# A change to a kernel

A Trainium2 kernel in Tile. Each change is traced through the code before it is run; then its result is given, and at the end why.

## The inputs

From the reference program:

~~~python
D_MODEL = 1024
BATCH = 1
SEQ = 256
DEPTH = 2
N_A_LAYERS = DEPTH // 2
N_B_LAYERS = DEPTH - N_A_LAYERS
LRU_WIDTH = 1280
LRU_BLOCK = 256
LRU_HEADS = LRU_WIDTH // LRU_BLOCK
CONV_WIDTH = 4
LRU_C = 8.0
N_HEADS = 8
N_KV_HEADS = 4
HEAD_DIM = 128
KV_GROUP = N_HEADS // N_KV_HEADS
MOBA_BLOCK = 256
MOBA_TOPK = 3
Q_CHUNK = 16
REL_BUCKETS = 32
REL_MAX_DIST = 128
D_FF = -(-8 * D_MODEL // (3 * 256)) * 256
RMS_EPS = 1e-6
NEG_INF = -1e30
PLE_DIM = 256
D_MIX = D_MODEL
MLA_HEADS = 8
MLA_NOPE = 64
MLA_ROPE = 32
MLA_V = 64
Q_LORA = 256
KV_LORA = 128
DIL_HEADS = 8
DIL_HEAD_DIM = 64
DIL_CONFIGS = ((128, 1), (512, 4), (2048, 16))
D_FF_2 = 2816
MACARON = 0.5
ROPE_THETA = 10000.0
EPS = 1e-6
Q_BLOCK = 128
NEG = -1e30
N_NORMS = 8
MLA_WIDTH = MLA_HEADS * MLA_V
DIL_WIDTH = DIL_HEADS * DIL_HEAD_DIM
N_IN = Q_LORA + KV_LORA + MLA_ROPE + 3 * DIL_WIDTH
_drawn_inputs = setup_inputs
def setup_inputs(seed=0):
    out = dict(first_inputs(seed))
    for name, value in second_inputs(seed + 1).items():
        if name != "x":
            out[name + "_2"] = value
    return out
def setup_inputs(seed=0):
    import zlib
    import numpy as np
    out = dict(_drawn_inputs(seed))
    spreads = {}
    factors = {'norm_mix': 8.0,
     'norm_ffn': 6.23,
     'lru_b_gates': 8.0,
     'kv_mod_b': 3.214,
     'kv_norm': 8.0,
     'rel_bias': 3.537,
     'q_norm_2': 8.0,
     'kv_norm_2': 4.403,
     'group_out_norm_2': 3.312}
    for name, (base, spread) in spreads.items():
        noise = np.random.default_rng([zlib.crc32(name.encode()), seed]).standard_normal(out[name].shape)
        drawn = base * np.exp(spread * noise) if base else spread * noise
        out[name] = __import__('jax').numpy.asarray(drawn.astype(out[name].dtype))
    for name, factor in factors.items():
        out[name] = (out[name] * factor).astype(out[name].dtype)
    return out
~~~

## The kernel

This version passes the check below. Parts that the changes do not touch are left out, as marked.

~~~python
import math
from bisect import insort
from contextlib import ExitStack
import numpy as np
import concourse.bass as bass
import concourse.bacc as bacc
import concourse.tile as tile
from concourse import mybir
from concourse.bass_utils import run_bass_kernel_spmd
FT = mybir.dt.float32
FR = mybir.dt.float32r
I32 = mybir.dt.int32
AF = mybir.ActivationFunctionType
OP = mybir.AluOpType
AX = mybir.AxisListType
P = 128
T = 256
D = 1024
KD = 8
# ... lines 20 to 23 left out
CH = 16
EPS = 1e-6
MASKED = -1e30
GRP = 6
def rows(a, k, cols):
    return a[k * P:(k + 1) * P, cols]
def span(n):
    return slice(n * P, (n + 1) * P)
class Phase:
    def __init__(self, kind, order, src, nk):
        self.kind, self.order, self.src, self.nk = kind, order, src, nk
        self.base = None
def dense(nu, nk, src, first=GRP):
# ... lines 37 to 41 left out
    return dense(nu, nk, src, first=0)
def moving(nk, src, units=1, width=4):
    return Phase("V", [(n * width + u, k) for n in range(units) for k in range(nk) for u in range(width)], src, nk)
# ... lines 45 to 65 left out
def gate_up(g, u, i):
    def src(a, n, k):
        j, c = divmod(n, 8)
        m = j * 4 + c % (4 if j < 5 else 2)
        return rows(a[u if c >= (4 if j < 5 else 2) else g][i], k, span(m))
    return moving(KD, src, 11)
def plan():
    ph = {}
    ph["lx"] = Phase("T", [(u, k) for k in range(4) for u in range(KL)]
                     + [(u, k) for v in range(0, KL, 2) for k in range(4, KD) for u in (v, v + 1)],
                     lambda a, u, k: rows(a["lru_w_in"][0], k, span(KL + u)), KD)
    ph["lg"] = Phase("T", [(h * 4 + u, k) for h in range(5) for u in range(4) for k in range(2)],
                     lambda a, n, k: rows(a["lru_w_gates"][0, n // 4], k, span(n % 4)), 2)
# ... lines 79 to 90 stand in the diff
        ph[f"b{l}gu0"] = gate_up("ffn_gate_2", "ffn_up_2", (l, 0))
        ph[f"b{l}dn0"] = moving(KF, lambda a, u, k, l=l: rows(a["ffn_down_2"][l, 0], k, span(u)), 1, 8)
        ph[f"b{l}vd"] = moving(KD, lambda a, u, k, l=l: rows(a["w_in_2"][l], k, slice(C2 + 1024 + u * P, C2 + 1152 + u * P)))
        ph[f"b{l}za"] = dense(6, KD, lambda a, u, k, l=l: rows(a["w_in_2"][l], k, z_cols(u)))
        ph[f"b{l}zb"] = inner(6, KD, lambda a, u, k, l=l: rows(a["w_in_2"][l], k, z_cols(6 + u)))
        ph[f"b{l}kn"] = inner(4, 1, lambda a, u, k, l=l: rows(a["w_kv_up_2"][l], k, kn_cols(u)))
        ph[f"b{l}vm"] = moving(1, lambda a, u, k, l=l: rows(a["w_kv_up_2"][l], k, v_cols(u)))
        ph[f"b{l}q"] = inner(8, 2, lambda a, u, k, l=l: rows(a["w_q_up_2"][l], k, q_cols(u)))
        ph[f"b{l}o"] = moving(8, lambda a, u, k, l=l: rows(a["w_out_2"][l], (k + 4) % 8, span(u)), 1, 8)
        ph[f"b{l}gu1"] = gate_up("ffn_gate_2", "ffn_up_2", (l, 1))
# ... lines 101 to 111 left out
def stream(a):
    out = np.zeros((NCH, P, CH, P), np.float32)
    for p in PLAN.values():
        for j, (u, k) in enumerate(p.order):
            c, b = divmod(p.base + j, CH)
            out[c, :, b, :] = p.src(a, u, k)
    return out.reshape(NCH, P, CH * P)
MODS = [("m", 0, 1), ("m", 0, 0), ("m", 0, 2), ("m", 0, 4), ("m", 0, 3), ("m", 0, 5),
        ("kv", 0, 0), ("kv", 0, 1),
        ("m", 1, 1), ("m", 1, 0), ("m", 1, 2), ("m", 1, 4), ("m", 1, 3), ("m", 1, 5)]
# ... lines 122 to 130 stand in the diff
def mod_stream(a):
    out = []
    for v, i in MOD_PART:
        kind, l, j = MODS[v]
# ... lines 135 to 142 stand in the diff
    return np.ascontiguousarray(np.concatenate(out))
def vec_list(a):
    return [("nm", a["norm_mix"]), ("nf", a["norm_ffn"]), ("kn", a["kv_norm"]), ("fn", a["final_norm"]),
            ("cw", a["lru_conv_w"]), ("cb", a["lru_conv_b"]), ("bg", a["lru_b_gates"]), ("lam", a["lru_lambda"]),
            ("c", a["c"]), ("mb", a["mod_b"]), ("kmb", a["kv_mod_b"]), ("ng", a["norm_gains_2"]),
            ("qn", a["q_norm_2"]), ("kvn", a["kv_norm_2"]), ("go", a["group_out_norm_2"])]
VEC_SIZES = [("nm", 16), ("nf", 16), ("kn", 8), ("fn", 8), ("cw", 40), ("cb", 10), ("bg", 20), ("lam", 10),
             ("c", 8), ("mb", 96), ("kmb", 16), ("ng", 128), ("qn", 4), ("kvn", 2), ("go", 16), ("cst", 16)]
# ... lines 151 to 198 left out
        self.real = None
        self.users = 0
        self.free_at = 0.0
class View:
    def __init__(self, mem, base, dims, off, part, dtype, chain):
        self.mem, self.base, self.dims, self.off = mem, base, dims, off
        self.part, self.dtype, self.chain = part, dtype, chain
# ... lines 206 to 210 left out
        part, off, dims = self.part, self.off, []
# ... lines 212 to 228 left out
    def bitcast(self, dt):
        return View(self.mem, self.base, self.dims, self.off, self.part, dt, self.chain + [("bitcast", dt)])
    def split(self, n):
        (size, st), = self.dims
        return View(self.mem, self.base, [(size // n, st * n), (n, st)], self.off, self.part, self.dtype,
                    self.chain + [("split", n)])
# ... lines 235 to 238 left out
    def flat(self):
        n = self.dims[0][0] * self.dims[1][0]
        return View(self.mem, self.base, [(n, 1)], self.off, self.part, self.dtype, self.chain + [("flat", None)])
    def to_broadcast(self, shape):
        v = View(self.mem, self.base, self.dims, self.off, self.part, self.dtype, self.chain + [("bc", shape)])
        v.dims = [(n, st if st and m == n else (st if m == n else 0)) for (m, st), n in zip(self.dims, shape[1:])]
        return v
    def region(self):
        return self.part[0], self.part[1], self.off, self.off + sum((n - 1) * st for n, st in self.dims) + 1
    def real(self):
        a = self.base(self.mem)
        for kind, x in self.chain:
            if kind == "idx":
                a = a[x]
            elif kind == "bitcast":
                a = a.bitcast(x)
            elif kind == "split":
                a = a.rearrange("p (a b) -> p a b", b=x)
            elif kind == "split_last":
                a = a.rearrange("p a (b c) -> p a b c", c=x)
            elif kind == "flat":
                a = a.rearrange("p a b -> p (a b)")
            else:
                a = a.to_broadcast(x)
        return a
# ... lines 264 to 283 left out
class Recorder:
# ... lines 285 to 294 left out
    def fixed(self, real, shape, dtype):
        m = Mem()
        m.real = real
        return self.view(m, lambda mem: mem.real, shape, dtype)
# ... lines 299 to 317 left out
    def add(self, eng, fn, writes, reads, cost, lat, after=None):
        o = Op()
        o.eng, o.fn, o.cost, o.lat = eng, fn, cost, lat
        o.seq, o.first, o.lead, o.table = len(self.ops), False, 1e9, None
# ... lines 322 to 349 left out
    def latest(self):
# ... lines 351 to 356 left out
        for o in reversed(self.ops):
            end = big
            for s in o.succ:
                lag = 0.0 if s.eng == o.eng == "tensor" else o.lat
                end = min(end, s.late - lag)
            for m in o.mems:
                f = first.get((m.tag, m.seq + len(self.slots[m.tag]) - 1))
                if f is not None and f.seq > o.seq:
                    end = min(end, f.late - o.lat)
            if o.eng == "tensor":
                if nxt is not None:
                    end = min(end, nxt.late)
                nxt = o
            o.late = -1e6 if o.first else end - o.cost
    def order(self):
# ... lines 372 to 378 left out
        pending = engines
# ... lines 380 to 392 left out
        def start_of(o, e):
# ... lines 394 to 402 left out
            for tag, ms in need.items():
                slots = self.slots[tag]
                _, done, first = self.count[tag]
# ... lines 406 to 411 left out
        total = len(self.ops)
# ... lines 413 to 416 left out
        table = {"exp", "sigmoid", "sqrt", "sin"}
        while total:
            best = None
            for e, lst in pending.items():
                tmin, cand = None, []
                for o in lst[:48]:
                    if o.late > reached + (min(lead, o.lead) if lead < 1e6 else lead):
                        continue
# ... lines 425 to 432 stand in the diff
                if tmin is None:
                    continue
                for t, o in cand:
                    if t <= tmin + 0.05:
                        break
                if best is None or t < best[0]:
                    best = (t, e, o)
            if best is None and lead < 1e6:
                lead = 1e9
                continue
            lead = self.LEAD
            if best is None:
# ... lines 445 to 455 stand in the diff
                o.end = t + clock.take(t, o.cost)
            free[e] = o.end
            if e == "tensor":
                reached = max(reached, o.late)
            if o.epoch is not None:
                left[o.epoch] -= 1
                now[2] = max(now[2], o.end + o.lat)
                while now[0] < len(self.epochs) and left[now[0]] == 0:
                    for tag, make in self.late_slots if now[0] == 0 else ():
                        self.slots[tag].append((now[2], len(self.slots[tag]) + 100, make))
# ... lines 466 to 492 left out
    def keep_busy(self, out, clock, a, b):
        bank = [s for s in self.slots["bank"] if s[0] <= a]
# ... lines 495 to 509 left out
TABLE_LOAD = 1.28
# ... lines 511 to 537 left out
class Engine:
    def __init__(self, rec, name):
        self.rec, self.name = rec, name
    def __getattr__(self, method):
        rec, name = self.rec, self.name
        def call(*args, after=None, slow=0.0, share=1, lead=1e9, **kw):
# ... lines 544 to 547 left out
            if method == "dma_start":
# ... lines 549 to 552 left out
                cost, lat = (0.1, 3.0) if name == "scalar" else (0.1 + n * 4 / 355e3, 2.5)
                lat += slow
            else:
                cost, lat = cost_of(name, method, out, reads, kw)
                cost /= share
            def fn():
                real = lambda v: v.real() if isinstance(v, View) else v
# ... lines 560 to 574 left out
class Halved:
# ... lines 576 to 578 left out
        return self.t[:, t, part, k * P:(k + 1) * P]
    def moved(self, k, part):
        return self.t[:, :, part, k * P:(k + 1) * P]
    def shape(self, ps):
# ... lines 583 to 588 stand in the diff
    def run(self, stop=None):
        with ExitStack() as ctx:
            self.memory(ctx)
            self.body()
# ... lines 593 to 596 left out
    def memory(self, ctx):
        tc, rec = self.tc, self.nc
        self.keep = ctx.enter_context(tc.tile_pool(name="keep", bufs=1))
        psum = ctx.enter_context(tc.tile_pool(name="psum", bufs=1, space=bass.MemoryType.PSUM))
        dram = ctx.enter_context(tc.tile_pool(name="dram", bufs=1, space=bass.MemoryType.DRAM))
        for tag, n, shape, dt, reserve in (("raw", 4, [P, CH * P], FT, None), ("whi", 5, [P, CH * P // 2], FR, None),
                                           ("wlo", 5, [P, CH * P // 2], FR, None), ("xhl", 1, [P, 2, 2, D], FR, None),
                                           ("sm", 32, [P, KL], FT, 2), ("n", 11, [P, 512], FT, 2),
                                           ("rb", 1, [P, T], FT, None), ("acc", 4, [P, T], FT, None),
                                           ("macc", 3, [P, D], FT, None)):
            rec.slot_tag(tag, [self.keep.tile(shape, dt, name=f"{tag}{i}") for i in range(n)], reserve)
# ... lines 608 to 613 stand in the diff
        self.opened = e
        pools, tc = self.pools, self.tc
        if e:
            self.part.close()
        self.part = pools.enter_context(ExitStack())
        pool = self.part.enter_context(tc.tile_pool(name=f"part{e}", bufs=1))
        for i, (m, shape, dt) in enumerate(self.nc.epochs[e]):
            m.real = pool.tile(shape, dt, name=f"part{e}_{i}")
    def const(self, shape, name, dt=FT):
        return self.nc.fixed(self.keep.tile(shape, dt, name=name), shape, dt)
# ... lines 624 to 627 left out
    def bank(self):
        return self.nc.slot("bank", [P, 512], FT)
    def tmp(self):
        return self.wide(T)
    def wide(self, n=512):
        return self.nc.slot("n", [P, 512], FT)[:, :n]
    def row(self):
        return self.nc.slot("macc", [P, D], FT)
# ... lines 636 to 641 left out
    def vec(self, name, i, n=1):
        o = VOFF[name] + i
        return self.vecs[:, o:o + n]
    def xn(self, t, h):
        return self.x[:, t, h * 512:(h + 1) * 512]
    def later(self, d, fn, mem=None, t=None, ks=()):
        self.pending.append((self.pe + d, fn, mem, t, ks))
    def run_due(self):
        due = [p for p in self.pending if p[0] <= self.pe]
        self.pending = [p for p in self.pending if p[0] > self.pe]
        for p in due:
            p[1]()
# ... lines 654 to 656 left out
        self.pending = [p for p in self.pending if not hit(p)]
# ... lines 658 to 673 left out
    def split(self, c):
        nc = self.nc
        while self.n_split <= min(c, 2 * NCH - 1):
            i = self.n_split
            self.prefetch(i // 2)
            n = CH * P // 2
            r = self.raw[i // 2][:, (i % 2) * n:(i % 2 + 1) * n]
            h, l = nc.slot("whi", [P, n], FR), nc.slot("wlo", [P, n], FR)
            step = n // 2 if self.fine else n
            for a in range(0, n, step):
                b = slice(a, a + step)
                nc.scalar.activation(h[:, b], r[:, b], AF.Copy)
                nc.vector.tensor_sub(l[:, b], r[:, b], h[:, b].bitcast(FT))
            self.w[i] = (h, l)
            self.n_split += 1
# ... lines 689 to 694 left out
    def mod(self, kind, l, j):
        v = MODS.index((kind, l, j))
        while any(w == v for w, _ in JOBS[self.n_job:]) or (self.job is not None and JOBS[self.n_job - 1][0] == v):
            for _ in self.job or self.start_job():
                pass
            self.job = None
        return self.mod_rows[v] if v in MOD_ROW else self.mods[:, v * 8:(v + 1) * 8]
    def start_job(self):
        v, i = JOBS[self.n_job]
# ... lines 704 to 710 stand in the diff
        self.nc.sync.dma_start(r, self.ins["wm"][MOD_PART[v, i] + part], slow=slow)
        return r
    def mod_col(self, v):
        nc = self.nc
        m = self.small(KD)
        for part in range(4):
            raw = self.mod_raw(v, 0, part, 0.0)
            for s in range(2):
                k = part * 2 + s
                w = raw[:, s * D:(s + 1) * D]
                nc.vector.tensor_tensor_reduce(w, w, self.crow, 1.0, 0.0, op0=OP.mult, op1=OP.add,
                                               accum_out=m[:, k:k + 1])
# ... lines 723 to 760 stand in the diff
            self.nc.tensor.matmul(ps[32 * s:32 * s + 32], self.cs[:, k:k + 1].to_broadcast([P, 32]),
                                  raw[:, s * 512:(s + 1) * 512], start=(part == 0), stop=(part == 1))
    def mod_pe(self, v, i):
# ... lines 764 to 785 stand in the diff
        m = self.small(4)
        nc.vector.tensor_reduce(m, pt.split(P)[:, :, ::32], axis=AX.X, op=OP.add)
        self.mod_done(v, m, 4 * i, 4)
    def mod_done(self, v, sums, o, n):
        nc = self.nc
        kind, l, j = MODS[v]
        b = self.vec("kmb", j * 8 + o, n) if kind == "kv" else self.vec("mb", l * 48 + j * 8 + o, n)
        m = self.mods[:, v * 8 + o:v * 8 + o + n]
        nc.vector.tensor_add(m, sums, b)
# ... lines 795 to 800 stand in the diff
        return g
    def mm3(self, ps, w, x, k, start, stop, shared=False):
        (wh, wl), mm = w, self.nc.tensor.matmul
        ps = x.shape(ps)
        kw = {"skip_group_check": True} if shared else {}
        mm(ps, wh, x.moved(k, 0), start=start, stop=False, **kw)
        mm(ps, wh, x.moved(k, 1), start=False, stop=False, **kw)
        mm(ps, wl, x.moved(k, 0), start=False, stop=stop, **kw)
        self.pe += 0.36
        self.run_due()
    def units(self, name, x, evict, each=1):
        for _ in self.steps(name, x, evict, each=each):
# ... lines 813 to 819 stand in the diff
            if u not in ps:
                b = u - u % each
                first = b not in ps
                ps[u] = self.bank() if first else ps[b][:, T:]
                seen[u] = 0
# ... lines 825 to 833 stand in the diff
        nk = p.nk
        cut = 0 if tail is None else nk - tail
        order = [(k, t, h) for k in range(cut) for t in range(2) for h in range(halves)]
        order += [(k, t, h) for t in range(2) for h in range(halves) for k in range(cut, nk)]
        ps, w = {}, {}
        mm = self.nc.tensor.matmul
        for k, t, h in order:
            if (k, h) not in w:
                w[k, h] = self.block(p.base + ((unit * nk + k) * halves + h) * 4, 4)
            if (t, h) not in ps:
                ps[t, h] = self.bank()
# ... lines 845 to 847 left out
            mm(o, x.held(at(k), t, 0), wl, start=False, stop=False)
            mm(o, x.held(at(k), t, 1), wh, start=False, stop=(k == nk - 1))
            self.pe += 0.68
# ... lines 851 to 858 stand in the diff
            self.nc.tensor.transpose(xt[:, j * P:(j + 1) * P], src[:, j * P:(j + 1) * P], self.ident)
        return xt
    def spread(self, t, xt, outs, k0, by_scalar=False):
        nc = self.nc
# ... lines 863 to 889 stand in the diff
        nc = self.nc
        if first:
            nc.scalar.activation(acc, src, AF.Square)
        else:
            s = self.tmp()
            nc.scalar.activation(s, src, AF.Square)
            nc.vector.tensor_add(acc, acc, s)
    def squares(self, n):
        acc = (self.acc_tile(), self.acc_tile()) if n > 1 else (self.acc_tile(),)
        def add(k, src):
            if k == n - 1:
                self.sumsq(acc[-1], src, True)
            else:
                self.sumsq(acc[0], src, k == 0)
# ... lines 904 to 907 left out
        ps = self.bank()
        m = self.small(2 * n)
        first = None
        for i, (acc, f) in enumerate(accs):
# ... lines 912 to 917 left out
        for i, (acc, f) in enumerate(accs):
# ... lines 919 to 929 left out
    def rstd(self, ss, f, eps=EPS):
        nc = self.nc
        c, m, r = self.small(1), self.small(1), self.small(1)
        if isinstance(eps, View):
            nc.vector.scalar_tensor_tensor(c, ss[:, 0:1], f, eps, op0=OP.mult, op1=OP.add)
        else:
            nc.vector.tensor_scalar(c, ss[:, 0:1], f, eps, op0=OP.mult, op1=OP.add)
        nc.vector.scalar_tensor_tensor(m, ss[:, 1:2], f, c, op0=OP.mult, op1=OP.add)
        nc.gpsimd.tensor_tensor(r, m, self.mhalf[:, :1], op=OP.pow)
        return r, m
    def square(self, src, ss, h):
        self.nc.scalar.activation(self.wide(src.shape[1]), src, AF.Square, accum_out=ss[:, h:h + 1])
# ... lines 942 to 949 left out
    def add_gated(self, g, then):
        nc = self.nc
        ss = {}
        def evict(t, h, ps):
            v = self.wide()
            nc.vector.tensor_mul(v, ps, g[:, h * 512:(h + 1) * 512])
            nc.vector.tensor_add(self.xn(t, h), self.xn(t, h), v)
            if h == 0:
                ss[t] = self.small(2)
            self.square(self.xn(t, h), ss[t], h)
            if h == 1:
                then(t, ss[t])
        return evict
    def add_normed(self, g, f, then, eps=None):
        nc = self.nc
        ss, held = {}, {}
        def evict(t, h, ps):
            if h == 0:
                ss[t], held[t] = self.small(2), []
            self.square(ps, ss[t], h)
            v = self.wide()
            nc.vector.tensor_mul(v, ps, g[:, h * 512:(h + 1) * 512])
            held[t].append(v)
            if h == 1:
                self.add_scaled(t, held[t], self.rstd(ss[t], f, eps[t] if eps else EPS)[0], then)
        return evict
    def add_scaled(self, t, v, r, then):
        s2 = self.small(2)
        for i in range(2):
            self.nc.vector.scalar_tensor_tensor(self.xn(t, i), v[i], r, self.xn(t, i), op0=OP.mult, op1=OP.add)
            self.square(self.xn(t, i), s2, i)
        then(t, s2)
    def modulate(self, outs, d=3.4):
        def then(t, ss):
            r = self.rstd(ss, 1.0 / D)[0]
            srcs = []
            for h in range(2):
                v = self.wide()
                self.nc.vector.tensor_scalar(v, self.xn(t, h), r, None, op0=OP.mult)
                srcs.append(v)
            self.turn_x(t, srcs, outs, d)
        return then
    def gained(self, outs, d=3.6):
        self.r, self.mean = {}, {}
        r, mean = self.r, self.mean
        def then(t, ss):
            r[t], mean[t] = self.rstd(ss, 1.0 / D)
            self.turn_x(t, [self.xn(t, 0), self.xn(t, 1)], outs, d)
        return then
    def body(self):
        nc, ins = self.nc, self.ins
        self.raw, self.w = {}, {}
        self.n_raw = self.n_split = self.n_job = 0
# ... lines 1003 to 1009 stand in the diff
        self.x = self.const([P, 2, D], "x")
        for t in range(2):
            nc.scalar.dma_start(self.x[:, t], ins["x"][t], slow=3.0)
        self.ident = self.const([P, P], "ident")
        nc.gpsimd.dma_start(self.ident, ins["ident"])
        self.ones = self.const([P, P], "ones")
        nc.vector.memset(self.ones, 1.0).first = True
        self.halves = self.const([P, P], "halves")
        nc.vector.memset(self.halves, 0.5)
        nc.idle = lambda bank: self.nc0.tensor.matmul(bank[:, :P], self.ones.real(), self.ones.real(), start=True,
# ... lines 1020 to 1022 left out
        self.mods = self.const([P, 8 * NMOD], "mods")
        self.cs = self.const([P, 8], "cs")
# ... lines 1025 to 1030 left out
        nc.scalar.activation(th, c, AF.Tanh, scale=0.5)
        nc.vector.scalar_tensor_tensor(out, th, 1.0, c, op0=OP.add, op1=OP.mult)
        nc.vector.tensor_scalar(out, out, 0.5, None, op0=OP.mult)
    def block1(self):
# ... lines 1035 to 1038 left out
        through = [b.flat()[:, :CH * P] for b in self.lru_tiles]
# ... lines 1040 to 1045 left out
        for t in range(2):
            ss = self.small(2)
            for i in range(2):
                self.square(self.xn(t, i), ss, i)
            r = self.rstd(ss, 1.0 / D)[0]
            for i in range(2):
                v = self.wide()
                nc.vector.tensor_scalar(v, self.xn(t, i), r, None, op0=OP.mult)
                xt[t, i] = self.transposed(v)
        g, sh = (self.mods[:, v * 8:(v + 1) * 8] for v in range(2))
        def ready(i):
# ... lines 1057 to 1063 stand in the diff
            raw = [self.mod_raw(v, 1, part, 0.0, through[2 * v + part]) for part in range(2)]
            for part in range(2):
                self.later(3.0 + 4 * v + 2 * part, lambda ps=ps, raw=raw[part], part=part: self.mod_products(ps, raw, part))
            self.later(5.1 + 4 * v, lambda v=v, ps=ps: self.mod_sums(v, 1, ps))
        self.prefetch(3)
        self.later(13.9, lambda: ready(1), h.mem, None, range(4, KD))
# ... lines 1070 to 1079 left out
        nc.scalar.activation(z, z, AF.Exp, scale=-1.0)
# ... lines 1081 to 1096 left out
    def lru(self, h):
        nc = self.nc
        sp4, nsp8 = self.decay()
        xc, tt, ig, q = self.lru_tiles
# ... lines 1101 to 1137 left out
        for u in self.steps("ly", h, gelu):
            if u == 0:
                nc.scalar.activation(tt, tt, AF.Sqrt, scale=0.25)
            i = u
            nc.vector.tensor_mul(ig[:, i], ig[:, i], tt[:, i])
            hs = self.tmp()
            nc.vector.tensor_tensor_scan(hs, q[:, i], ig[:, i], 0.0, op0=OP.mult, op1=OP.add)
            y = self.tmp()
            nc.vector.tensor_mul(y, hs, zs[:, i])
            self.hilo(yh[:, i], y)
# ... lines 1148 to 1156 stand in the diff
        hid = Halved(self.tl([2, 2, FF], FR))
        gg = {}
        def put(j, t, v, n):
            self.later(1.3, lambda: self.turned(t, v, [(hid, None, None)], 4 * j), hid.mem, t, range(4 * j, 4 * j + n))
        def evict(unit):
            j, up = divmod(unit, 2)
            col = lambda t: r[t] if r else None
            def gate(t, ps):
                n = ps.shape[1]
                v = self.wide(n)
                if r:
                    hr = self.small(1)
                    nc.vector.tensor_scalar(hr, r[t], 0.5, None, op0=OP.mult)
                    nc.scalar.activation(v, ps, AF.Tanh, scale=hr)
                else:
                    nc.scalar.activation(v, ps, AF.Tanh, scale=0.5)
                nc.vector.scalar_tensor_tensor(v, v, 1.0, ps, op0=OP.add, op1=OP.mult)
                return v
            def product(t, v, ps):
                if r:
                    nc.vector.scalar_tensor_tensor(v, ps, r[t], v, op0=OP.mult, op1=OP.mult)
                else:
                    nc.vector.tensor_mul(v, v, ps)
            def go(t, h, ps):
                if unit == 10:
                    v = gate(t, ps[:, :T])
                    product(t, v, ps[:, T:])
                    put(j, t, v, 2)
                elif up:
                    v = gg.pop(t)
                    product(t, v, ps)
                    put(j, t, v, 4)
                else:
                    gg[t] = gate(t, ps)
            return go
# ... lines 1192 to 1194 left out
    def ffn1(self, l, h):
# ... lines 1196 to 1202 left out
        if l == 0:
            self.moba_memory()
            then = self.modulate([(h, self.mod("kv", 0, 1), self.mod("kv", 0, 0)),
                                  (self.hq, self.mod("m", 1, 1), self.mod("m", 1, 0))], 9.5)
            out = h, self.hq
        else:
# ... lines 1209 to 1211 left out
            def then(t, ss):
                r = self.rstd(ss, 1.0 / D)[0]
                s2 = self.small(2)
                for i in range(2):
                    nc.vector.scalar_tensor_tensor(self.xn(t, i), self.xn(t, i), r, fn[:, i * 512:(i + 1) * 512],
                                                   op0=OP.mult, op1=OP.mult)
                    self.square(self.xn(t, i), s2, i)
                after(t, s2)
# ... lines 1220 to 1223 left out
        ps = self.bank()
# ... lines 1225 to 1252 left out
    def relative_bias(self):
        nc, ins = self.nc, self.ins
        m, rel = self.row(), self.small(8)[:33]
        oh, row = m[:33, :384], m[:8, 512:896]
# ... lines 1257 to 1259 left out
        ps = self.bank()
        nc.tensor.matmul(ps[:8, :384], rel, oh, start=True, stop=True)
        nc.scalar.activation(row, ps[:8, :384], AF.Copy)
        self.rows = nc.fixed(self.scr, [8, 384], FT)
        nc.gpsimd.dma_start(self.rows, row)
    def bias_tiles(self):
        nc = self.nc
        flip = self.wide(P)
        nc.gpsimd.dma_start(flip, self.ins["flip"], lead=25.0)
        for pair in range(4):
            b = self.wide()
            for i in range(2):
                src = bass.AP(tensor=self.scr.tensor, offset=self.scr.offset + (2 * pair + i) * 384, ap=[[1, P], [1, T]])
                dst = b[:, i * T:(i + 1) * T]
                nc.add("gpsimd", lambda dst=dst, src=src: self.nc0.gpsimd.dma_start(dst.real(), src), [dst], [self.rows],
                       0.5, 2.2).lead = 25.0
            ps = self.bank()
            nc.tensor.matmul(ps, flip, b, start=True, stop=True)
# ... lines 1278 to 1284 stand in the diff
        self.bias, self.kT, self.vn, self.qT = self.tl([8, T]), self.tl([4, T]), self.tl([2, 512]), self.tl([8, T])
        self.hq, self.oh = Halved(self.tl([2, 2, D], FR)), self.tl([KD, 2 * T], FR)
    def moba(self, hk, hq):
        nc = self.nc
        bias, kT, vn, qT, oh = self.bias, self.kT, self.vn, self.qT, self.oh
        self.bias_tiles()
        self.embed(1)
        def keep(dst):
            return lambda u, ps: nc.scalar.activation(dst[:, u], ps, AF.Copy)
        self.natural("kv", hk, lambda t, h, ps: keep(vn)(t, ps), tail=None)
        self.units("kk", hk, keep(kT))
        def head(u):
            g = u // 2
            ps = []
            def o(v, w):
                ps.append(self.bank())
                self.weighted((ps[0][:, :T], v, w))
            yield from self.attention(qT[:, u], kT[:, g], lambda s: vn[:, s, g * P:(g + 1) * P],
                                      (bias[:, u, P:], bias[:, u]), P ** -0.5, o)
            t = self.tmp()
            nc.vector.tensor_copy(t, ps[0][:, :T])
            self.hilo(oh[:, u], t)
        self.pipeline(head(u) for u in self.steps("aq", hq, keep(qT)))
        gate = self.mod("m", 1, 2)
# ... lines 1309 to 1314 stand in the diff
        for g in gens:
            if g is not None:
                live.append(g)
            live = [x for x in live if next(x, self) is not self]
        while live:
            live = [x for x in live if next(x, self) is not self]
    def rope_tables(self):
        nc, ins = self.nc, self.ins
# ... lines 1323 to 1327 left out
        nc.gpsimd.dma_start(pi, bass.AP(tensor=pos.tensor, offset=pos.offset, ap=[[0, P], [1, T]]))
        nc.vector.tensor_copy(pf, pi)
        cst = lambda i: self.vec("cst", i)
        magic = 12582912.0
        two_pi = 2.0 * math.pi
        parts = []
# ... lines 1334 to 1366 left out
    def ffn2(self, l, i, h):
# ... lines 1368 to 1378 left out
        then = self.gained([(h, self.gain(l, 6 if i else 2), None)])
# ... lines 1380 to 1404 left out
        for t, parts in enumerate(((0,), (1, 2))):
# ... lines 1406 to 1414 left out
    def mixer(self, l, h):
# ... lines 1416 to 1444 left out
        def z(u, ps):
# ... lines 1446 to 1456 left out
            if i < 4:
                if i % 2 == 0:
                    held[i] = ps
                else:
                    dst = (qd, kd)[i // 2]
# ... lines 1462 to 1494 left out
        def heads(i, j):
# ... lines 1496 to 1500 left out
            if j == 3:
                for t in range(2):
                    o, ss, m, r = om[i][:, :, t], self.small(1), self.small(1), self.small(1)
# ... lines 1504 to 1535 left out
        then = self.gained([(hn, self.gain(l, 4), None)])
# ... lines 1537 to 1539 left out
    def embed(self, l):
        nc = self.nc
        ph = Tall(nc.slot("wlo", [P, CH * P // 2], FR).split(2 * T))
        for k in range(2):
            v = self.tmp()
            nc.gpsimd.dma_start(v, self.ins["pt"][:, l * 2 + k], lead=40.0)
            self.hilo(ph.t[:, k], v)
        def evict(t, i, ps):
            v = self.wide()
            nc.scalar.activation(v, ps, AF.Copy, scale=0.5)
            if (l, t) not in self.embedded:
                self.embedded[l, t] = nc.fixed(self.pls[2 * l + t], [P, D], FT)
            nc.gpsimd.dma_start(self.embedded[l, t][:, i * 512:(i + 1) * 512], v)
        self.natural(f"b{l}pl", ph, evict, halves=2)
    def ple(self, l, h):
        nc = self.nc
        r = self.r
        pl = [self.row() for _ in range(2)]
# ... lines 1558 to 1561 left out
        hr, ss = {}, {}
        hn = None if l else self.xhl()
        after = None if l else self.gained([(hn, self.gain(1, 0), None)])
        def gate(i):
            def evict(t, _, ps):
                if i == 0:
                    hr[t], ss[t] = self.small(1), self.small(2)
                    nc.vector.tensor_scalar(hr[t], r[t], 0.5, None, op0=OP.mult)
                th, u = self.wide(), pl[t][:, half(i)]
                nc.scalar.activation(th, ps, AF.Tanh, scale=hr[t])
                nc.vector.scalar_tensor_tensor(u, th, 1.0, u, op0=OP.add, op1=OP.mult)
                self.square(u, ss[t], i)
                nc.vector.tensor_mul(u, u, grow[:, half(i)])
                if i == 0:
                    return
                rt = self.rstd(ss[t], 1.0 / D)[0]
                if l == 0:
                    self.add_scaled(t, [pl[t][:, half(0)], u], rt, after)
                    return
                for j in range(2):
                    nc.vector.scalar_tensor_tensor(self.xn(t, j), pl[t][:, half(j)], rt, self.xn(t, j), op0=OP.mult,
                                                   op1=OP.add)
                    nc.sync.dma_start(self.out[t * P:(t + 1) * P, half(j)], self.xn(t, j))
            return evict
        for i in range(2):
            self.natural(f"b{l}pg", h, gate(i), unit=i, tail=None)
# ... lines 1588 to 1594 stand in the diff
    return {
        "ws": stream(a),
        "wm": mod_stream(a),
        "vec": np.ascontiguousarray(np.concatenate(cols, axis=1)),
        "x": np.ascontiguousarray(a["x"][0].reshape(2, P, D)),
        "pt": np.ascontiguousarray(a["p_2"][:, 0].transpose(0, 2, 1).reshape(4, P, T).transpose(1, 0, 2)),
        "pos": np.ascontiguousarray(a["positions_2"].reshape(1, T)),
        "rel": np.concatenate([a["rel_bias"].T, np.full((1, 8), MASKED, np.float32)]),
        "onehot": onehot_rows(),
        "masks": masks(),
        "ident": np.eye(P, dtype=np.float32),
# ... lines 1606 to 1612 stand in the diff
    a = {k: np.asarray(v) for k, v in inputs.items()}
    nc = bacc.Bacc("TRN2", target_bir_lowering=False, num_devices=1)
    data = {f"in_{k}_dram": v for k, v in arrays(a).items()}
    ins = {k: nc.dram_tensor(f"in_{k}_dram", s, I32 if k == "pos" else FT, kind="ExternalInput").ap()
           for k, s in IN_SHAPES.items()}
    out = nc.dram_tensor("out_0_dram", OUT_SHAPE, FT, kind="ExternalOutput").ap()
    with tile.TileContext(nc) as tc:
        Program(tc, ins, out).run()
    r = run_bass_kernel_spmd(nc, [data], core_ids=[0])
    return np.ascontiguousarray(r.results[0]["out_0_dram"].reshape(1, T, D))
~~~

## The check

Each version is built for the chip and then run in the instruction-level simulator with its race detector on. The run must end, and the outputs must be finite and agree with the reference within bounds. A version can fail by a data race, a semaphore race, a deadlock, NaN or inf, wrong values, a read of memory that it has not written, or a refusal by the build. The simulator fills memory that was never written with NaN and refuses most reads of bytes that still belong to an earlier tile. Tile gives a tile its slot at its first write; tiles of one tag take their slots in the order in which the code first writes them, while other ready work may be reordered; a deadlock over slots is found when the kernel is built.

## Change 1, to the kernel above

~~~diff
--- before.py
+++ after.py
@@ -79,12 +79,13 @@
     ph["ly"] = inner(KL, KD, lambda a, u, k: rows(a["lru_w_in"][0], k, span(u)))
     ph["lo"] = moving(KL, lambda a, u, k: rows(a["lru_w_out"][0], k, span(u)), 1, 8)
     for l in range(2):
-        ph[f"b{l}pl"] = moving(2, lambda a, u, k, l=l: rows(a["w_ple_2"][l], k, span(u)), 1, 8)
         if l == 1:
+            ph["b1pl"] = moving(2, lambda a, u, k: rows(a["w_ple_2"][1], k, span(u)), 1, 8)
             ph["kv"] = moving(KD, lambda a, u, k: rows(a["w_kv"], k, span(4 + u)))
             ph["kk"] = dense(4, KD, lambda a, u, k: rows(a["w_kv"], k, span(u)))
             ph["aq"] = dense(KD, KD, lambda a, u, k: rows(a["attn_w_q"][0], k, span(u)))
             ph["ao"] = moving(KD, lambda a, u, k: rows(a["attn_w_o"][0], k, span(u)), 1, 8)
+            ph["b0pl"] = moving(2, lambda a, u, k: rows(a["w_ple_2"][0], k, span(u)), 1, 8)
         ph[f"gu{l}"] = gate_up("ffn_w_gate", "ffn_w_up", l)
         ph[f"dn{l}"] = moving(KF, lambda a, u, k, l=l: rows(a["ffn_w_down"][l], k, span(u)), 1, 8)
     for l in range(2):
@@ -122,9 +123,9 @@
 NMOD = len(MODS)
 MOD_PE = (0, 1, 2, 3, 4)
 MOD_ROW = (2, 5, 10, 13)
-JOBS = [(0, 0), (1, 0), (0, 1), (1, 1), (2, 0), (2, 1), (3, 0), (3, 1), (4, 0), (4, 1)]
+JOBS = [(0, 0), (1, 0), (0, 1), (1, 1), (3, 0), (4, 0), (3, 1), (4, 1), (2, 0), (2, 1)]
 JOBS += [(v, 0) for v in (6, 7, 8, 9, 5, 10, 11, 12, 13)]
-JOB_AT = [0, 0, 0, 0, 5, 5, 5, 5, 5, 5, 18, 22, 26, 30, 35, 41, 46, 51, 66]
+JOB_AT = [0, 0, 0, 0, 0, 0, 0, 0, 5, 5, 22, 26, 29, 32, 36, 42, 47, 52, 66]
 MOD_PART = {}
 for _v, _i in JOBS:
     MOD_PART[_v, _i] = sum(2 if v in MOD_PE else 4 for v, i in MOD_PART)
@@ -135,8 +136,6 @@
         w = (a["kv_mod_w"] if kind == "kv" else a["mod_w"][l])[:, j * D:(j + 1) * D]
         if v in MOD_PE:
             w = w[:, i * 512:(i + 1) * 512].reshape(2, 4, P, 512)
-        elif v in MOD_ROW:
-            w = w.reshape(4, 2, P, D)
         else:
             w = w.T.reshape(4, 2, P, D)
         out.append(w.transpose(0, 2, 1, 3).reshape(-1, P, 2 * D))
@@ -425,8 +424,6 @@
                     t = start_of(o, e)
                     if t is None:
                         continue
-                    if o.table and not o.table & table:
-                        t += TABLE_LOAD
                     cand.append((t, o))
                     if tmin is None or t < tmin:
                         tmin = t
@@ -445,11 +442,12 @@
                 raise RuntimeError("no instruction can go: " + str({e: [(o.seq, [m.tag for m in o.mems if m.real is None]) for o in l[:3]]
                                                                     for e, l in pending.items() if l}))
             t, e, o = best
+            total -= 1
+            pending[e].remove(o)
+            load = TABLE_LOAD if o.table and not o.table & table else 0.0
+            o.start, o.end = t, t + load + o.cost
             if o.table:
                 table = table & o.table or set(o.table)
-            total -= 1
-            pending[e].remove(o)
-            o.start, o.end = t, t + o.cost
             if e == "tensor":
                 if self.idle and free[e] and t - free[e] > 1.0:
                     self.keep_busy(out, clock, free[e], t - 0.5)
@@ -583,6 +581,7 @@
         return ps.split(P)
 class Program:
     TAIL = 5
+    BORDER = 8.0
     def __init__(self, tc, ins, out):
         self.tc, self.nc0, self.ins, self.out = tc, tc.nc, ins, out
         self.nc = Recorder(tc.nc)
@@ -608,6 +607,7 @@
         rec.slot_tag("bank", [psum.tile([P, 512], FT, name=f"bank{i}") for i in range(8)], 1)
         self.scr = dram.tile([8, 384], FT, name="scr")
         self.pls = dram.tile([4, P, D], FT, name="pls")
+        self.modr = dram.tile([4, D], FT, name="modr")
     def enter(self, e):
         if e <= self.opened:
             return
@@ -704,7 +704,7 @@
         self.n_job += 1
         if v in MOD_PE:
             return self.mod_pe(v, i)
-        return self.mod_row(v) if v in MOD_ROW else self.mod_col(v)
+        return self.mod_col(v)
     def mod_raw(self, v, i, part, slow, r=None):
         if r is None:
             r = self.nc.slot("raw", [P, CH * P], FT)
@@ -723,38 +723,6 @@
             if part < 3:
                 yield
         self.mod_done(v, m, 0, KD)
-    def mod_row(self, v):
-        nc = self.nc
-        acc = self.row()
-        bias = None
-        for part in range(4):
-            raw = self.mod_raw(v, 0, part, 0.0)
-            if part == 3:
-                bias = [self.mod_bias(v, h) for h in range(2)]
-            for s in range(2):
-                k = part * 2 + s
-                w, col = raw[:, s * D:(s + 1) * D], self.cs[:, k:k + 1]
-                if k == 0:
-                    nc.vector.tensor_scalar(acc, w, col, None, op0=OP.mult)
-                else:
-                    nc.vector.scalar_tensor_tensor(acc, w, col, acc, op0=OP.mult, op1=OP.add)
-            if part < 3:
-                yield
-        for h in range(2):
-            self.row_sum(v, h, acc[:, h * 512:(h + 1) * 512], self.ones if MODS[v][2] == 2 else self.halves, acc,
-                         bias[h])
-    def mod_bias(self, v, h):
-        b = self.wide()
-        i = 9 + MOD_ROW.index(v)
-        self.nc.sync.dma_start(b[:1], self.ins["rows"][i:i + 1, h * 512:(h + 1) * 512])
-        return b
-    def row_sum(self, v, h, acc, by, out, b):
-        nc = self.nc
-        nc.vector.tensor_add(acc[:1], acc[:1], b[:1])
-        ps = self.bank()
-        nc.tensor.matmul(ps, by, acc, start=True, stop=True)
-        nc.scalar.activation(out[:, h * 512:(h + 1) * 512], ps, AF.Copy)
-        self.mod_rows[v] = out
     def mod_products(self, ps, raw, part):
         for s in range(4):
             k = part * 4 + s
@@ -764,22 +732,15 @@
         ps = self.bank()
         raw = self.mod_raw(v, i, 0, 0.0)
         yield
-        bias = self.mod_bias(v, i) if v in MOD_ROW else None
         last = self.mod_raw(v, i, 1, 0.0)
         self.mod_products(ps, raw, 0)
         yield
         self.mod_products(ps, last, 1)
-        self.mod_sums(v, i, ps, bias)
-    def mod_sums(self, v, i, ps, bias=None):
+        self.mod_sums(v, i, ps)
+    def mod_sums(self, v, i, ps):
         nc = self.nc
         acc = self.wide()
         nc.scalar.activation(acc, ps, AF.Copy)
-        if v in MOD_ROW:
-            if i == 0:
-                self.mod_rows[v] = self.row()
-            self.row_sum(v, i, acc, self.vec("cst", 6 if MODS[v][2] == 2 else 7).to_broadcast([P, P]),
-                         self.mod_rows[v], bias)
-            return
         pt = self.bank()
         for j in range(4):
             nc.tensor.transpose(pt[:, j * P:(j + 1) * P], acc[:, j * P:(j + 1) * P], self.ident)
@@ -795,6 +756,20 @@
         if (kind == "kv" and j == 1) or (kind == "m" and j in (1, 4)):
             g = self.vec("kn", o, n) if kind == "kv" else self.vec("nm" if j == 1 else "nf", l * 8 + o, n)
             nc.vector.scalar_tensor_tensor(m, m, 1.0, g, op0=OP.add, op1=OP.mult)
+        if v in MOD_ROW:
+            if j == 5:
+                nc.vector.tensor_scalar(m, m, 0.5, None, op0=OP.mult)
+            i = MOD_ROW.index(v)
+            if o == 0:
+                self.mod_dram[v] = nc.fixed(self.modr[i], [1, D], FT)
+            dst = bass.AP(tensor=self.modr.tensor, offset=self.modr.offset + i * D + o * P, ap=[[1, P], [P, n]])
+            row = self.mod_dram[v][:, o * P:(o + n) * P]
+            nc.add("gpsimd", lambda: self.nc0.gpsimd.dma_start(dst, m.real()), [row], [m], 0.6, 3.0)
+            if o + n == KD:
+                self.mod_rows[v] = self.row()
+                src = bass.AP(tensor=self.modr.tensor, offset=self.modr.offset + i * D, ap=[[0, P], [1, D]])
+                out = self.mod_rows[v]
+                nc.add("gpsimd", lambda: self.nc0.gpsimd.dma_start(out.real(), src), [out], [self.mod_dram[v]], 0.6, 3.0)
     def fixed_row(self, i):
         g, r = self.row(), self.ins["rows"]
         self.nc.gpsimd.dma_start(g, bass.AP(tensor=r.tensor, offset=r.offset + i * D, ap=[[0, P], [1, D]]))
@@ -813,7 +788,7 @@
             pass
     def steps(self, name, x, evict, at=lambda k, u: k, each=1):
         p = PLAN[name]
-        seen, ps = {}, {}
+        seen, ps, done = {}, {}, []
         for j, (u, k) in enumerate(p.order):
             self.fine = j < (48 if name == "lx" else 32)
             w = self.block(p.base + j)
@@ -825,9 +800,14 @@
             seen[u] += 1
             self.flush(x.mem, at(k, u), None)
             self.mm3(ps[u][:, :T], w, x, at(k, u), seen[u] == 1 and first, seen[u] == p.nk, each > 1)
-            if seen[u] == p.nk:
-                evict(u, ps[u][:, :T])
-                yield u
+            if seen[u] < p.nk:
+                continue
+            done.append(u)
+            if each == 1 or all(seen.get(v, 0) == p.nk for v in range(u - u % each, u - u % each + each)):
+                for v in done:
+                    evict(v, ps[v][:, :T])
+                    yield v
+                done = []
         self.fine = False
     def natural(self, name, x, evict, unit=0, halves=1, tail=0, at=lambda k: k):
         p = PLAN[name]
@@ -851,8 +831,8 @@
             if k == nk - 1:
                 evict(t, h, o)
             self.run_due()
-    def turned(self, t, src, outs, k0=0):
-        self.spread(t, self.transposed(src), outs, k0)
+    def turned(self, t, src, outs, k0=0, by_scalar=False):
+        self.spread(t, self.transposed(src), outs, k0, by_scalar)
     def transposed(self, src):
         xt = self.bank()[:, :src.shape[1]]
         for j in range(src.shape[1] // P):
@@ -863,27 +843,30 @@
         n = xt.shape[1] // P
         for dst, g, sh in outs:
             u = xt[:, :n * P]
-            bc = lambda c: c[:, k0:k0 + n, None].to_broadcast([P, n, P])
-            if by_scalar:
+            hi, lo = (dst.t[:, t, i, k0 * P:(k0 + n) * P] for i in range(2))
+            cols = [(slice(j * P, (j + 1) * P), slice(k0 + j, k0 + j + 1)) for j in range(n)]
+            if g is not None and sh is None:
+                for a, k in cols:
+                    nc.scalar.activation(hi[:, a], u[:, a], AF.Copy, scale=g[:, k])
+                    nc.vector.scalar_tensor_tensor(lo[:, a], u[:, a], g[:, k], hi[:, a].bitcast(FT), op0=OP.mult,
+                                                   op1=OP.subtract)
+                continue
+            if sh is not None:
                 v = self.wide(n * P)
-                for j in range(n):
-                    a = slice(j * P, (j + 1) * P)
-                    nc.scalar.activation(v[:, a], u[:, a], AF.Identity, scale=g[:, k0 + j:k0 + j + 1],
-                                         bias=sh[:, k0 + j:k0 + j + 1])
-                u, g, sh = v, None, None
-            if g is not None:
-                v = self.wide(n * P)
-                nc.vector.tensor_mul(v.split(P), u.split(P), bc(g))
+                if by_scalar:
+                    for a, k in cols:
+                        nc.scalar.activation(v[:, a], u[:, a], AF.Identity, scale=g[:, k], bias=sh[:, k])
+                else:
+                    bc = lambda c: c[:, k0:k0 + n, None].to_broadcast([P, n, P])
+                    nc.vector.tensor_mul(v.split(P), u.split(P), bc(g))
+                    nc.vector.tensor_add(v.split(P), v.split(P), bc(sh))
                 u = v
-            if sh is not None:
-                nc.vector.tensor_add(u.split(P), u.split(P), bc(sh))
-            hi, lo = (dst.t[:, t, i, k0 * P:(k0 + n) * P] for i in range(2))
             nc.scalar.activation(hi, u, AF.Copy)
             nc.vector.tensor_sub(lo, u, hi.bitcast(FT))
     def turn_x(self, t, srcs, outs, d):
         def go():
             for h in range(2):
-                self.turned(t, srcs[h], outs, 4 * h)
+                self.turned(t, srcs[h], outs, 4 * h, outs[0][2] is not None)
         for dst, _, _ in outs[:1]:
             self.later(d, go, dst.mem, t, range(KD))
     def sumsq(self, acc, src, first=False):
@@ -1003,7 +986,7 @@
         self.job = None
         self.fine = False
         self.pe, self.pending = 0.0, []
-        self.mod_rows = {}
+        self.mod_rows, self.mod_dram = {}, {}
         self.embedded = {}
         self.vecs = self.const([P, NVEC], "vecs")
         nc.scalar.dma_start(self.vecs, ins["vec"])
@@ -1057,7 +1040,7 @@
             for t in range(2):
                 self.spread(t, xt[t, i], [(h, g, sh)], 4 * i, by_scalar=t == 1)
         ready(0)
-        self.n_job = 4
+        self.n_job = 8
         self.prefetch(1)
         for v in range(2):
             ps = self.bank()
@@ -1148,9 +1131,24 @@
         self.c_row()
         gate = self.mod("m", 0, 2)
         h = self.xhl()
-        then = self.modulate([(h, self.mod("m", 0, 4), self.mod("m", 0, 3))], 8.0)
+        through = [b.flat()[:, :CH * P] for b in (tt, ig, q, xc)]
+        parts = [(v, i, part) for i in range(2) for v in (3, 4) for part in range(2)]
+        raw = {}
+        def load(n):
+            for x in parts[len(raw):n]:
+                raw[x] = self.mod_raw(*x, 0.0, through[len(raw)] if len(raw) < 4 else None)
+        load(4)
+        then = self.modulate([(h, *(self.mods[:, v * 8:(v + 1) * 8] for v in (3, 4)))], self.BORDER)
         self.natural("lo", Tall(yh), self.add_gated(gate, then), halves=2, tail=self.TAIL)
-        self.embed(0)
+        load(8)
+        for i in range(2):
+            for v in (3, 4):
+                ps = self.bank()
+                for part in range(2):
+                    self.mod_products(ps, raw[v, i, part], part)
+                    self.pe += 1.06
+                    self.run_due()
+                self.mod_sums(v, i, ps)
         return h
     def hidden(self, name, h, r=None):
         nc = self.nc
@@ -1278,7 +1276,7 @@
             for i in range(2):
                 nc.scalar.activation(self.bias[:, 2 * pair + i], ps[:, i * T:(i + 1) * T], AF.Copy)
     def c_row(self):
-        self.crow = self.fixed_row(13)
+        self.crow = self.fixed_row(9)
         self.silu(self.crow, self.crow, self.row())
     def moba_memory(self):
         self.epoch()
@@ -1309,6 +1307,7 @@
         h = self.xhl()
         then = self.modulate([(h, self.mod("m", 1, 4), self.mod("m", 1, 3))])
         self.natural("ao", Tall(oh), self.add_gated(gate, then), halves=2, tail=self.TAIL)
+        self.embed(0)
         return h
     def pipeline(self, gens):
         live = []
@@ -1588,7 +1587,7 @@
         return hn
 IN_SHAPES = {"ws": (NCH, P, CH * P), "wm": (4 * NMOD, P, 2 * D), "vec": (P, NVEC), "x": (2, P, D),
              "pt": (P, 4, T), "pos": (1, T), "rel": (33, 8), "onehot": (33, 384), "masks": (P, 2 * T),
-             "ident": (P, P), "flip": (P, P), "rows": (14, D)}
+             "ident": (P, P), "flip": (P, P), "rows": (10, D)}
 OUT_SHAPE = (T, D)
 def arrays(a):
     cols = [v.reshape(-1, P).T for _, v in vec_list(a)] + [const_cols()]
@@ -1606,7 +1605,6 @@
         "flip": np.ascontiguousarray(np.eye(P, dtype=np.float32)[::-1]),
         "rows": np.ascontiguousarray(np.concatenate(
             [a["norm_gains_2"][:, 1::2].reshape(8, D), a["final_norm"].reshape(1, D)]
-            + [a["mod_b"][MODS[v][1]].reshape(6, D)[MODS[v][2]:MODS[v][2] + 1] for v in MOD_ROW]
             + [a["c"].reshape(1, D)])),
     }
 def kernel(**inputs):
~~~

### Trace

1. The diff in order.
   - `plan`: `b0pl` moves behind `ao`, and `b1pl` stays before `kv`.
   - `JOBS`/`JOB_AT`: modulation jobs (3,*) and (4,*) come before (2,*). The lists hold 19 and 19 entries.
   - `mod_stream`: row-type vectors are now transposed like the column ones.
   - `order`: table-load cost enters `o.end` instead of candidate ranking.
   - `BORDER = 8.0`, a new DRAM tile `modr` [4, D].
   - `mod_row`, `mod_bias`, `row_sum` go. `mod_done` now sends columns to `modr` and reads them back broadcast into a `macc` row.
   - `steps`: eviction is delayed until a shared bank's units are all complete.
   - `spread`/`turned`/`turn_x`: per-block scalar scaling, `by_scalar`.
   - `block1`: `n_job = 8`.
   - The `lo` phase: jobs for v = 3, 4 done by hand with `load`, `mod_products`, `mod_sums`. `embed(0)` moves after `ao`.
   - `rows` shrinks to 10, and `c_row` reads row 9.

2. Do the moved `pl` phases meet their stream blocks? Recorded use is lo, gu0, dn0, then in `moba` `embed(1)`, kv, kk, aq, ao, `embed(0)`, then gu1. The plan dictionary now holds gu0, dn0, b1pl, kv, kk, aq, ao, b0pl, gu1. The orders agree.

3. Are `rows` indices in bounds? Rows 0 to 7 are gains, 8 is `final_norm`, 9 is c. `fixed_row(13)` became `fixed_row(9)`, and `IN_SHAPES` has 10. Consistent.

4. Does the DRAM round trip put values in the right place? For v = 5: o = 0, n = 8. The source `m` is [128, 8]. The destination AP `[[1, P], [P, n]]` sends (p, j) to i·1024 + j·128 + p, which is feature j·128+p. The readback `[[0, P], [1, D]]` broadcasts it over 128 partitions. For v = 2: halves o = 0 (n = 4) and o = 4 (n = 4), `mod_dram` made at o = 0, readback at o+n = 8. The readback names `[self.mod_dram[v]]` as read and the writes name `row` of the same memory, so the recorder links them. The factor 0.5 applies at j == 5 only, as the removed `halves` choice did. The hand-built APs carry modr's tensor, and Tile supplies the DMA wait that the Trainium skill (DMA: Bandwidth & Descriptors) asks for between dependent DMAs. `dst`, `m`, `out` are per-call locals, so the lambdas hold correct values. Closed.

5. Is `mod_col` right for v = 5, 10, 13? The stream layout is `w.T.reshape(4, 2, P, D)` for each, and the bias is added in `mod_done`. `crow` is used until job 13, whose row is allocated after its last `tensor_tensor_reduce`, so the three `macc` slots are not asked for a fourth at that point by this chain. Other holders are partly left out.

6. Does the shared-bank delay in `steps` hold? With each = 2, units u and u+1 share a bank. `done` collects both and records their evictions after both reach nk; Tile keeps the TensorE write and the reader of one bank of a tile apart. With each = 1 the eviction follows immediately. For `lx` order (v, v+1), the pair ends together. Closed.

7. Is `spread` arithmetic sound? With g only: hi = g·u rounded to FR by ScalarE, lo = u·g − hi. One PSUM tensor input `u`, one SBUF input `hi`, scalar from SBUF: legal for VectorE. With g and sh: v = g·u + sh, then hi and lo. Fine, provided g and sh hold written values.

8. Who writes g and sh for the phase after `lo`? Previously `self.mod("m", 0, 4)` and `self.mod("m", 0, 3)` forced their jobs to be recorded before `modulate`. Now `self.mods[:, v * 8:(v + 1) * 8] for v in (3, 4)` is a bare slice, and `self.n_job = 8` skips jobs (3,0), (4,0), (3,1), (4,1). The only writer is `mod_done` inside the new loop after `natural("lo", ...)`. Does that loop finish recording before the deferred `go` reads the columns?

9. Count `self.pe`. `natural` for `lo` has nk = 10 (KL = 1280/128), halves = 2, tail = 5, cut = 5. The first 5·2·2 = 20 trips cover k 0 to 4. Then the order is (t0,h0), (t0,h1), (t1,h0), (t1,h1), 5 trips each. At the end of (t0,h1), `add_gated` calls `then(0, ss)`. Call pe there A. `then` reaches `turn_x` and `self.later(d, go, ...)` with d = 8.0, due at A + 8.0.
   - The remaining 10 trips at 0.68 bring pe to A + 6.8. Not yet due. t = 1 is queued for A + 14.8.
   - Loop i = 0, v = 3, part 0: `mod_products`, pe = A + 7.86, `run_due` does nothing.
   - part 1: pe = A + 8.92, `run_due` finds A + 8.0 ≤ A + 8.92 and calls `go` for t = 0.
   - Only afterwards comes `self.mod_sums(v, i, ps)` for (3, 0). The sums for (4,0), (3,1), (4,1) follow later, the last at A + 6.8 + 8·1.06 = A + 15.28.

10. Could another line hold `go` back? `run_due` tests only `p[0] <= self.pe`. The flush by `x.mem` can only make it earlier. Could the recorder reorder the write ahead of the read? The read is recorded first, so the later `mod_done` write is a write-after-read and must wait. For t = 1, `go` is due at A + 14.8. pe reaches A + 14.22 after the seventh part and A + 15.28 after the eighth, before (4,1) is summed, so it too reads columns 4 to 7 of v = 4 too early.

11. What do the bytes hold? `self.mods` comes from `self.const`, a `keep` tile with no printed fill. v = 3 and 4 have no other printed writer, since jobs 4 to 7 are skipped. So they are never-written SBUF, which the simulator has as NaN. `by_scalar` is true here (`outs[0][2] is not None`), so the first reader is the ScalarE `Identity` with `scale=g[:, k], bias=sh[:, k]`. Its v, hi and lo become NaN and feed `gu0`.

12. Weighing: the DRAM round trip, the stream order and the shared banks close. The read of mods columns 24 to 39 before `mod_done` is fixed by recording order and met on every schedule. The forecast is that NaN appears in the hidden activations of the first feed-forward and spreads to the output. A report as an unwritten read would be the same fault by its other name.

Verdict before the run: it produces NaN or inf (chance of passing: 8 in 100).

### Result

The version read memory that it had not written, or went out of bounds.

~~~text
RuntimeError: Attempt to read data for sbuf tensor mods_146 (id: 78) accessed memory that's uninitialized
~~~

## Trying a fix

Steps 8 to 11 found this fault: `mods_146` in the message is the `self.mods` tile, its uninitialized bytes the columns of v = 3 and 4. Both `go` calls must be recorded after the last `mod_sums`; raising `BORDER` past the loop's `pe` does this and keeps the new order.

~~~diff
--- before.py
+++ after.py
@@ -582,5 +582,5 @@
 class Program:
     TAIL = 5
-    BORDER = 8.0
+    BORDER = 24.0
     def __init__(self, tc, ins, out):
         self.tc, self.nc0, self.ins, self.out = tc, tc.nc, ins, out
~~~

The first `go` becomes due at A + 24.0, the second at A + 30.8, while the loop ends at A + 15.28, so all four sums are recorded first. The flush on `h.mem` likely calls each before `gu0` reads its half of `h`. Four `n` slots of 11 stay held longer, which leaves seven for the sums. A slot deadlock or an error hidden behind the first stop remains possible, but less likely than a pass. Chance of passing: 83 in 100.

The patched version passed the check.

The pass confirms that, with `BORDER = 24.0`, the check finds no unwritten read or deadlock; the patched version was not run on a chip. The patch cures the fault and keeps the new job order, but gives up recording either `go` inside the loop. That the flush calls both in time was a guess at left-out lines. Calling `go` directly after the last `mod_sums` would not depend on a count.

## Why change 1 failed

The lines of `add` that link operations are left out, but the message and the patch bear out the rule: the recorder orders a read after a write only if the write was recorded first. Before the change, `self.mod("m", 0, 4)` and `self.mod("m", 0, 3)` finished their jobs before `modulate` queued the reader.

A chip would be harmed too (not run): by the code's order the scale and shift for t = 0, and the last four shift columns for t = 1, come from stale SBUF bytes, and nothing recomputes the result.

The trace in hindsight. The cause was right, but the predicted form was not: the run stopped at the read, before any NaN was reported. Steps 8 to 10 decided it, and their sums hold when recounted.

Step 11, "Its v, hi and lo become NaN and feed `gu0`", is false: the simulator refused the read. Step 12, "the forecast is that NaN appears in the hidden activations", is false for the same reason.

Step 11 also rested on left-out lines for the absence of an initial fill; the message settles that. Step 5 left other `macc` holders open. The patched version keeps the `modr` round trip, the moved phases and the shared-bank delay, so its pass settles those doubts for the checker only.

To carry over. When a change replaces a call that forces a producer with a bare slice, and the consumer is queued by a progress counter, add up the counter to the due point, or to a flush that comes earlier, and check that every column the consumer reads has its write recorded by then.
